# Filler matmuls on the tensor engine at the start of the two gated FFNs and of the SGU mixer

A Trainium2 kernel in raw Bass, reviewed for correctness before it was run.

## The reference

~~~python
import math
import jax, jax.numpy as jnp
from jax import lax
import numpy as np
D_MODEL = 1024
BATCH = 1
SEQ = 512
DEPTH = 1
HEAD_DIM = 64
N_Q_HEADS = 8
N_KV_HEADS = 2
GQA_GROUP = N_Q_HEADS // N_KV_HEADS
D_ATTN = N_Q_HEADS * HEAD_DIM
D_KV = N_KV_HEADS * HEAD_DIM
N_CONV_GROUPS = 8
D_CONV = D_MODEL - D_ATTN
D_MIX = D_ATTN + D_CONV
D_IN = D_ATTN + 2 * D_KV + 3 * D_CONV
WINDOW = 128
BLOCK = 128
CONV_WIDTH = 3
D_FF = 2816
ROPE_THETA = 10000.0
EPS = 1e-6
N_MOD = 6
def rms_norm(x, g):
    xf = x.astype(jnp.float32)
    y = xf * lax.rsqrt(jnp.mean(xf * xf, axis=-1, keepdims=True) + EPS)
    return (y * g.astype(jnp.float32)).astype(x.dtype)
def causal_dwconv3(x, w, b=None):
    s = x.shape[1]
    xp = jnp.pad(x, ((0, 0), (CONV_WIDTH - 1, 0), (0, 0)))
    y = xp[:, 0:s] * w[0] + xp[:, 1:s + 1] * w[1] + xp[:, 2:s + 2] * w[2]
    if b is not None:
        y = y + b
    return y
def rope(x, positions):
    half = HEAD_DIM // 2
    inv_freq = ROPE_THETA ** (-jnp.arange(0, half, dtype=jnp.float32) / half)
    ang = positions.astype(jnp.float32)[..., None] * inv_freq
    cos = jnp.cos(ang)[:, :, None, :]
    sin = jnp.sin(ang)[:, :, None, :]
    xf = x.astype(jnp.float32)
    x1, x2 = xf[..., :half], xf[..., half:]
    out = jnp.concatenate([x1 * cos - x2 * sin, x2 * cos + x1 * sin], axis=-1)
    return out.astype(x.dtype)
def sliding_window_attention(q, k, v, sinks):
    bsz, s = q.shape[0], q.shape[1]
    nb = s // BLOCK
    qb = q.reshape(bsz, nb, BLOCK, N_KV_HEADS, GQA_GROUP, HEAD_DIM)
    kb = k.reshape(bsz, nb, BLOCK, N_KV_HEADS, HEAD_DIM)
    vb = v.reshape(bsz, nb, BLOCK, N_KV_HEADS, HEAD_DIM)
    pad = ((0, 0), (1, 0), (0, 0), (0, 0), (0, 0))
    keys = jnp.concatenate([jnp.pad(kb, pad)[:, :-1], kb], axis=2)
    vals = jnp.concatenate([jnp.pad(vb, pad)[:, :-1], vb], axis=2)
    scores = jnp.einsum('bnqhgd,bnkhd->bnhgqk', qb, keys).astype(jnp.float32)
    scores = scores * (1.0 / math.sqrt(HEAD_DIM))
    qi = jnp.arange(BLOCK)[:, None]
    kj = jnp.arange(2 * BLOCK)[None, :]
    diff = qi + BLOCK - kj
    band = (diff >= 0) & (diff < WINDOW)
    blk = jnp.arange(nb)[:, None, None]
    valid = band[None] & ((blk > 0) | (kj[None] >= BLOCK))
    scores = jnp.where(valid[None, :, None, None], scores, -1e30)
    sink = sinks.astype(jnp.float32).reshape(1, 1, N_KV_HEADS, GQA_GROUP, 1, 1)
    sink = jnp.broadcast_to(sink, scores.shape[:-1] + (1,))
    probs = jax.nn.softmax(jnp.concatenate([scores, sink], axis=-1), axis=-1)[..., :-1]
    out = jnp.einsum('bnhgqk,bnkhd->bnqhgd', probs.astype(v.dtype), vals)
    return out.reshape(bsz, s, D_ATTN)
def first_inputs(seed: int = 0) -> dict:
    key = jax.random.key(seed)
    ks = jax.random.split(key, 20)
    f32 = jnp.float32
    nrm = lambda k, shape, scale: (jax.random.normal(k, shape, f32) * scale)
    gain = lambda k, shape: 1.0 + 0.05 * jax.random.normal(k, shape, f32)
    L = DEPTH
    return {
        "x": jax.random.normal(ks[0], (BATCH, SEQ, D_MODEL), f32),
        "c": jax.random.normal(ks[1], (BATCH, D_MODEL), f32),
        "positions": jnp.arange(SEQ, dtype=jnp.int32)[None, :]
                     + jax.random.randint(ks[2], (BATCH, 1), 0, 4096, dtype=jnp.int32),
        "ada_w": nrm(ks[3], (L, D_MODEL, N_MOD * D_MODEL), 0.5 * D_MODEL ** -0.5),
        "ada_b": nrm(ks[4], (L, N_MOD * D_MODEL), 0.02),
        "norm1_g": gain(ks[5], (L, D_MODEL)),
        "w_in": nrm(ks[6], (L, D_MODEL, D_IN), D_MODEL ** -0.5),
        "b_in": nrm(ks[7], (L, D_IN), 0.02),
        "conv_w": nrm(ks[8], (L, CONV_WIDTH, D_CONV), CONV_WIDTH ** -0.5),
        "attn_sinks": nrm(ks[9], (L, N_Q_HEADS), 0.5),
        "out_norm_attn_g": gain(ks[10], (L, D_ATTN)),
        "out_norm_conv_g": gain(ks[11], (L, D_CONV)),
        "w_o": nrm(ks[12], (L, D_MIX, D_MODEL), D_MIX ** -0.5),
        "norm2_g": gain(ks[13], (L, D_MODEL)),
        "w_up": nrm(ks[14], (L, D_MODEL, 2 * D_FF), D_MODEL ** -0.5),
        "ffn_conv_w": nrm(ks[15], (L, CONV_WIDTH, D_FF), CONV_WIDTH ** -0.5),
        "ffn_conv_b": nrm(ks[16], (L, D_FF), 0.02),
        "w_down": nrm(ks[17], (L, D_FF, D_MODEL), D_FF ** -0.5),
        "final_norm_g": gain(ks[18], (D_MODEL,)),
    }
def first_block(x, c, positions, ada_w, ada_b, norm1_g, w_in, b_in, conv_w, attn_sinks,
              out_norm_attn_g, out_norm_conv_g, w_o, norm2_g, w_up, ffn_conv_w,
              ffn_conv_b, w_down, final_norm_g):
    bsz, s, _ = x.shape
    c_act = jax.nn.silu(c)
    for l in range(DEPTH):
        mod = c_act @ ada_w[l] + ada_b[l]
        sh1, sc1, g1, sh2, sc2, g2 = [m[:, None, :] for m in jnp.split(mod, N_MOD, axis=-1)]
        h = rms_norm(x, norm1_g[l]) * (1.0 + sc1) + sh1
        proj = h @ w_in[l] + b_in[l]
        q, k, v, gb, gc, xs = jnp.split(
            proj, np.cumsum([D_ATTN, D_KV, D_KV, D_CONV, D_CONV]).tolist(), axis=-1)
        q = rope(q.reshape(bsz, s, N_Q_HEADS, HEAD_DIM), positions)
        k = rope(k.reshape(bsz, s, N_KV_HEADS, HEAD_DIM), positions)
        v = v.reshape(bsz, s, N_KV_HEADS, HEAD_DIM)
        y_attn = sliding_window_attention(q, k, v, attn_sinks[l])
        y_conv = gc * causal_dwconv3(gb * xs, conv_w[l])
        y = jnp.concatenate([rms_norm(y_attn, out_norm_attn_g[l]),
                             rms_norm(y_conv, out_norm_conv_g[l])], axis=-1)
        x = x + g1 * (y @ w_o[l])
        h = rms_norm(x, norm2_g[l]) * (1.0 + sc2) + sh2
        u = h @ w_up[l]
        gate, val = u[..., :D_FF], u[..., D_FF:]
        f = jax.nn.silu(causal_dwconv3(gate, ffn_conv_w[l], ffn_conv_b[l])) * val
        x = x + g2 * (f @ w_down[l])
    return rms_norm(x, final_norm_g)
DEPTH_2 = 2
N_MIXERS = 2
CHUNK = 64
RMS_EPS = 1e-6
RWKV_HEAD = 64
RWKV_HEADS = D_MODEL // RWKV_HEAD
DECAY_LORA = max(32, int(round(1.8 * D_MODEL ** 0.5 / 32)) * 32)
A_LORA = max(32, int(round(1.8 * D_MODEL ** 0.5 / 32)) * 32)
GATE_LORA = max(32, int(round(0.6 * D_MODEL ** 0.8 / 32)) * 32)
GN_EPS = 64e-5
N_SHIFT_MIX = 6
SGU_BLOCK = 128
D_SGU = D_MODEL
SGU_GROUPS = 8
SGU_GROUP_DIM = D_SGU // SGU_GROUPS
LN_EPS = 1e-5
D_FF_2 = -(-8 * D_MODEL // (3 * 256)) * 256
N_A = (DEPTH_2 + 1) // N_MIXERS + (0 if N_MIXERS == 2 else 0)
N_B = DEPTH_2 // N_MIXERS
def _rmsnorm(x, g):
    x32 = x.astype(jnp.float32)
    y = x32 * lax.rsqrt(jnp.mean(x32 * x32, axis=-1, keepdims=True) + RMS_EPS)
    return (y * g.astype(jnp.float32)).astype(x.dtype)
def _token_shift(x):
    return jnp.pad(x[:, :-1], ((0, 0), (1, 0), (0, 0)))
def _rwkv7_scan(r, w, k, v, a, b):
    B, T, H, N = r.shape
    def step(S, inp):
        r_t, w_t, k_t, v_t, a_t, b_t = inp
        sa = jnp.einsum('bhij,bhj->bhi', S, a_t)
        S = (S * w_t[:, :, None, :]
             + sa[..., None] * b_t[:, :, None, :]
             + v_t[..., None] * k_t[:, :, None, :])
        y = jnp.einsum('bhij,bhj->bhi', S, r_t)
        return S, y
    xs = tuple(jnp.moveaxis(t, 1, 0) for t in (r, w, k, v, a, b))
    S0 = jnp.zeros((B, H, N, N), jnp.float32)
    _, y = lax.scan(step, S0, xs)
    return jnp.moveaxis(y, 0, 1)
def _rwkv7_time_mix(x, mix, w_rkv, w0, w1, w2, a0, a1, a2, g1, g2,
                    k_k, k_a, r_k, gn_w, gn_b, w_o):
    B, T, D = x.shape
    H, N = RWKV_HEADS, RWKV_HEAD
    f32 = jnp.float32
    xx = _token_shift(x) - x
    xs = x[None] + xx[None] * mix[:, None, None, :]
    r, k, v = jnp.einsum('cbtd,cde->cbte', xs[:3], w_rkv)
    xw, xa, xg = xs[3], xs[4], xs[5]
    w_raw = (w0 + jnp.tanh(xw @ w1) @ w2).astype(f32)
    w_log = -jax.nn.softplus(-w_raw) - 0.5
    decay = jnp.exp(-jnp.exp(w_log))
    a = jax.nn.sigmoid(a0 + (xa @ a1) @ a2)
    g = jax.nn.sigmoid(xg @ g1) @ g2
    heads = lambda t: t.reshape(B, T, H, N).astype(f32)
    kk = heads(k * k_k)
    kk = kk / jnp.maximum(jnp.sqrt(jnp.sum(kk * kk, axis=-1, keepdims=True)), 1e-12)
    k = k * (1.0 + (a - 1.0) * k_a)
    r_h, k_h, v_h, a_h = heads(r), heads(k), heads(v), heads(a)
    y = _rwkv7_scan(r_h, decay.reshape(B, T, H, N), k_h, v_h, -kk, kk * a_h)
    mu = jnp.mean(y, axis=-1, keepdims=True)
    var = jnp.mean(jnp.square(y - mu), axis=-1, keepdims=True)
    y = (y - mu) * lax.rsqrt(var + GN_EPS)
    y = y * gn_w.reshape(H, N).astype(f32) + gn_b.reshape(H, N).astype(f32)
    y = y + jnp.sum(r_h * k_h * r_k.astype(f32), axis=-1, keepdims=True) * v_h
    y = y.reshape(B, T, D).astype(x.dtype)
    return (y * g) @ w_o
def _sgu_mixer(x, w_in, b_in, ln_w, ln_b, ws, bs, w_out):
    B, T, D = x.shape
    h = jax.nn.gelu(x @ w_in + b_in, approximate=False)
    u, v = jnp.split(h, 2, axis=-1)
    v32 = v.astype(jnp.float32)
    mu = jnp.mean(v32, axis=-1, keepdims=True)
    var = jnp.mean(jnp.square(v32 - mu), axis=-1, keepdims=True)
    v = ((v32 - mu) * lax.rsqrt(var + LN_EPS) * ln_w.astype(jnp.float32)
         + ln_b.astype(jnp.float32)).astype(x.dtype)
    n_blk = T // SGU_BLOCK
    vb = v.reshape(B, n_blk, SGU_BLOCK, SGU_GROUPS, SGU_GROUP_DIM)
    chunk_id = jnp.arange(SGU_BLOCK) // CHUNK
    mask = chunk_id[None, :] <= chunk_id[:, None]
    ws_m = jnp.where(mask[None], ws, jnp.zeros((), ws.dtype))
    s = jnp.einsum('gij,bnjgc->bnigc', ws_m, vb) + bs.T[None, None, :, :, None]
    s = s.reshape(B, T, D_SGU)
    return (u * s) @ w_out
def _swiglu(x, w_gate, w_up, w_down):
    return (jax.nn.silu(x @ w_gate) * (x @ w_up)) @ w_down
def second_inputs(seed: int = 0) -> dict:
    key = jax.random.key(seed)
    ks = jax.random.split(key, 32)
    D = D_MODEL
    nrm = lambda k, shape, scale: jax.random.normal(k, shape, jnp.float32) * scale
    return {
        "x": nrm(ks[0], (BATCH, SEQ, D), 1.0),
        "norm_gains": 1.0 + nrm(ks[1], (DEPTH_2, 4, D), 0.1),
        "rwkv_mix": jax.random.uniform(ks[2], (N_A, N_SHIFT_MIX, D), jnp.float32),
        "rwkv_w_rkv": nrm(ks[3], (N_A, 3, D, D), D ** -0.5),
        "rwkv_w0": jax.random.uniform(ks[4], (N_A, D), jnp.float32, -6.5, -1.5),
        "rwkv_w1": nrm(ks[5], (N_A, D, DECAY_LORA), D ** -0.5),
        "rwkv_w2": nrm(ks[6], (N_A, DECAY_LORA, D), 0.5 * DECAY_LORA ** -0.5),
        "rwkv_a0": nrm(ks[7], (N_A, D), 0.1),
        "rwkv_a1": nrm(ks[8], (N_A, D, A_LORA), D ** -0.5),
        "rwkv_a2": nrm(ks[9], (N_A, A_LORA, D), 0.5 * A_LORA ** -0.5),
        "rwkv_g1": nrm(ks[10], (N_A, D, GATE_LORA), D ** -0.5),
        "rwkv_g2": nrm(ks[11], (N_A, GATE_LORA, D), GATE_LORA ** -0.5),
        "rwkv_k_k": 0.85 + nrm(ks[12], (N_A, D), 0.05),
        "rwkv_k_a": 1.0 + nrm(ks[13], (N_A, D), 0.05),
        "rwkv_r_k": -0.04 + nrm(ks[14], (N_A, RWKV_HEADS, RWKV_HEAD), 0.02),
        "rwkv_gn_w": 1.0 + nrm(ks[15], (N_A, D), 0.1),
        "rwkv_gn_b": nrm(ks[16], (N_A, D), 0.02),
        "rwkv_w_o": nrm(ks[17], (N_A, D, D), D ** -0.5),
        "sgu_w_in": nrm(ks[18], (N_B, D, 2 * D_SGU), D ** -0.5),
        "sgu_b_in": nrm(ks[19], (N_B, 2 * D_SGU), 0.02),
        "sgu_ln_w": 1.0 + nrm(ks[20], (N_B, D_SGU), 0.1),
        "sgu_ln_b": nrm(ks[21], (N_B, D_SGU), 0.02),
        "sgu_ws": nrm(ks[22], (N_B, SGU_GROUPS, SGU_BLOCK, SGU_BLOCK), SGU_BLOCK ** -0.5),
        "sgu_bs": 1.0 + nrm(ks[23], (N_B, SGU_GROUPS, SGU_BLOCK), 0.1),
        "sgu_w_out": nrm(ks[24], (N_B, D_SGU, D), D_SGU ** -0.5),
        "ffn_w_gate": nrm(ks[25], (DEPTH_2, D, D_FF_2), D ** -0.5),
        "ffn_w_up": nrm(ks[26], (DEPTH_2, D, D_FF_2), D ** -0.5),
        "ffn_w_down": nrm(ks[27], (DEPTH_2, D_FF_2, D), D_FF_2 ** -0.5),
    }
def second_block(x, norm_gains,
              rwkv_mix, rwkv_w_rkv, rwkv_w0, rwkv_w1, rwkv_w2, rwkv_a0, rwkv_a1, rwkv_a2,
              rwkv_g1, rwkv_g2, rwkv_k_k, rwkv_k_a, rwkv_r_k, rwkv_gn_w, rwkv_gn_b, rwkv_w_o,
              sgu_w_in, sgu_b_in, sgu_ln_w, sgu_ln_b, sgu_ws, sgu_bs, sgu_w_out,
              ffn_w_gate, ffn_w_up, ffn_w_down):
    for i in range(DEPTH_2):
        j = i // N_MIXERS
        h = _rmsnorm(x, norm_gains[i, 0])
        if i % N_MIXERS == 0:
            h = _rwkv7_time_mix(h, rwkv_mix[j], rwkv_w_rkv[j], rwkv_w0[j], rwkv_w1[j],
                                rwkv_w2[j], rwkv_a0[j], rwkv_a1[j], rwkv_a2[j], rwkv_g1[j],
                                rwkv_g2[j], rwkv_k_k[j], rwkv_k_a[j], rwkv_r_k[j],
                                rwkv_gn_w[j], rwkv_gn_b[j], rwkv_w_o[j])
        else:
            h = _sgu_mixer(h, sgu_w_in[j], sgu_b_in[j], sgu_ln_w[j], sgu_ln_b[j],
                           sgu_ws[j], sgu_bs[j], sgu_w_out[j])
        x = x + _rmsnorm(h, norm_gains[i, 1])
        h = _rmsnorm(x, norm_gains[i, 2])
        h = _swiglu(h, ffn_w_gate[i], ffn_w_up[i], ffn_w_down[i])
        x = x + _rmsnorm(h, norm_gains[i, 3])
    return x
def setup_inputs(seed=0):
    out = dict(first_inputs(seed))
    for name, value in second_inputs(seed + 1).items():
        if name != "x":
            out[name + "_2"] = value
    return out
def reference(
    x, c, positions, ada_w, ada_b, norm1_g, w_in, b_in, conv_w, attn_sinks, out_norm_attn_g,
    out_norm_conv_g, w_o, norm2_g, w_up, ffn_conv_w, ffn_conv_b, w_down, final_norm_g,
    norm_gains_2, rwkv_mix_2, rwkv_w_rkv_2, rwkv_w0_2, rwkv_w1_2, rwkv_w2_2, rwkv_a0_2,
    rwkv_a1_2, rwkv_a2_2, rwkv_g1_2, rwkv_g2_2, rwkv_k_k_2, rwkv_k_a_2, rwkv_r_k_2, rwkv_gn_w_2,
    rwkv_gn_b_2, rwkv_w_o_2, sgu_w_in_2, sgu_b_in_2, sgu_ln_w_2, sgu_ln_b_2, sgu_ws_2, sgu_bs_2,
    sgu_w_out_2, ffn_w_gate_2, ffn_w_up_2, ffn_w_down_2,
):
    x = first_block(
        x, c, positions, ada_w, ada_b, norm1_g, w_in, b_in, conv_w, attn_sinks, out_norm_attn_g,
        out_norm_conv_g, w_o, norm2_g, w_up, ffn_conv_w, ffn_conv_b, w_down, final_norm_g,
    )
    return second_block(
        x, norm_gains_2, rwkv_mix_2, rwkv_w_rkv_2, rwkv_w0_2, rwkv_w1_2, rwkv_w2_2, rwkv_a0_2,
        rwkv_a1_2, rwkv_a2_2, rwkv_g1_2, rwkv_g2_2, rwkv_k_k_2, rwkv_k_a_2, rwkv_r_k_2,
        rwkv_gn_w_2, rwkv_gn_b_2, rwkv_w_o_2, sgu_w_in_2, sgu_b_in_2, sgu_ln_w_2, sgu_ln_b_2,
        sgu_ws_2, sgu_bs_2, sgu_w_out_2, ffn_w_gate_2, ffn_w_up_2, ffn_w_down_2,
    )
_drawn_inputs = setup_inputs
def setup_inputs(seed=0):
    import zlib
    import numpy as np
    out = dict(_drawn_inputs(seed))
    spreads = {}
    factors = {'attn_sinks': 3.502, 'ffn_conv_b': 6.948, 'sgu_b_in_2': 4.075, 'sgu_ln_b_2': 7.987}
    for name, (base, spread) in spreads.items():
        noise = np.random.default_rng([zlib.crc32(name.encode()), seed]).standard_normal(out[name].shape)
        drawn = base * np.exp(spread * noise) if base else spread * noise
        out[name] = __import__('jax').numpy.asarray(drawn.astype(out[name].dtype))
    for name, factor in factors.items():
        out[name] = (out[name] * factor).astype(out[name].dtype)
    return out
~~~

## The kernel before

This version passed the check below.

Parts that the change does not touch are left out, as marked.

~~~python
from contextlib import ExitStack
import numpy as np
import concourse.bass as bass
from concourse import mybir
F32 = mybir.dt.float32
F32R = mybir.dt.float32r
I32 = mybir.dt.int32
ALU = mybir.AluOpType
ACT = mybir.ActivationFunctionType
AX_X = mybir.AxisListType.X
P = 128
T = 512
D = 1024
KD = D // P
NT = T // P
DFF = 2816
KF = DFF // P
HALF = KF // 2
HD = 64
NQ, NKV = 8, 2
DA = NQ * HD
KA = DA // P
RAW = 4
EPS = 1e-6
TWO_PI = 2 * np.pi
# ... lines 26 to 28 left out
ROUND = float(1.5 * 2 ** 23)
MASKED = -1e30
# ... lines 31 to 50 left out
def wait(eng, sem, value):
    if isinstance(value, int) and value <= 0:
        return
    eng.wait_ge(sem, value)
# ... lines 55 to 59 left out
def tile_at(t, k):
    if isinstance(k, int):
        return t[:, k, :]
    return t[:, bass.ds(k, 1), :].rearrange("p a n -> p (a n)")
def cols_at(t, start, n):
    return t[:, start:start + n] if isinstance(start, int) else t[:, bass.ds(start, n)]
def col_at(t, k):
    if isinstance(k, int):
        return t[:, k:k + 1]
    return t[:, bass.ds(k, 1)]
def build(nc, A, out):
    ctx = ExitStack()
    def sb(name, shape, dt=F32):
        return ctx.enter_context(nc.sbuf_tensor(name, shape, dt))
    def sem(name):
        return ctx.enter_context(nc.semaphore(name))
# ... lines 76 to 81 left out
    ident = sb("ident", [P, P])
    ones = sb("ones", [P, P])
    tmp = sb("tmp", [P, 3, T])
    sq = sb("sq", [P, 2, T])
# ... lines 86 to 91 left out
    bank = [ctx.enter_context(nc.psum_tensor(f"bank{i}", [P, T], F32)) for i in range(8)]
    NORM_BANK, ADA_BANKS = 4, (7, 6, 6)
# ... lines 94 to 128 left out
    VB = -(-n_vec // P)
    vecs = sb("vecs", [P, VB * P])
    def v(name, k=0):
        return col_at(vecs, col[name] + k)
    landed = [sem(f"raw{s}_landed") for s in range(RAW)]
    hi_ready, lo_ready = sem("hi_ready"), sem("lo_ready")
    unit_done, ada_done, ada_pool_done = sem("unit_done"), sem("ada_done"), sem("ada_pool_done")
    n_units = [0, 0]
    def raw_unit(at, kts):
        return raw[:, at.raw_slot, 0:kts * P]
    def load(sp, at, parts, freed):
        if freed is not None:
            wait(sp, *freed)
        for dst, src in parts:
            sp.dma_start(dst, src).then_inc(landed[at.raw_slot], 16)
    def unit_parts(at, w, ks, cols):
        k0, kts = ks
        src = cols_at(w[k0 * P:(k0 + kts) * P, :], *cols).rearrange("(k p) n -> p k n", p=P)
        return [(raw[:, at.raw_slot, 0:kts * P].rearrange("p (k n) -> p k n", n=P), src)]
    def split_hi(act, at, kts=KD):
        act.wait_ge(landed[at.raw_slot], landed_at(at))
        wait(act, unit_done, at.plus(-2).count)
        act.activation(whi[:, at.slot, 0:kts * P], raw_unit(at, kts), ACT.Copy).then_inc(hi_ready, 1)
    def split_lo(dve, at, kts=KD):
        dve.wait_ge(landed[at.raw_slot], landed_at(at))
        dve.wait_ge(hi_ready, at.count)
        dve.tensor_tensor(wlo[:, at.slot, 0:kts * P], raw_unit(at, kts),
                          whi[:, at.slot, 0:kts * P].bitcast(F32), ALU.subtract).then_inc(lo_ready, 1)
    def unit_products(pe, at, kts, dst, rhs_hi, rhs_lo, first, last, k_ready=None, ks=None,
                      k_done=None):
        ks = range(kts) if ks is None else ks
        if ks[0] == 0:
            pe.wait_ge(lo_ready, at.count)
        for k in ks:
            if k_ready is not None:
                k_ready(k)
            hi, lo = (w[:, at.slot, k * P:(k + 1) * P] for w in (whi, wlo))
            pe.matmul(dst, hi, rhs_hi(k), start=first and k == 0, stop=False)
            pe.matmul(dst, hi, rhs_lo(k), start=False, stop=False)
            mm = pe.matmul(dst, lo, rhs_hi(k), start=False, stop=last and k == kts - 1)
            if k_done is not None and k < kts - 1:
                mm.then_inc(k_done, 1)
        if ks[-1] == kts - 1:
            mm.then_inc(unit_done, 1)
    sq_ready, acc_step, sum_step = count("sq_ready"), count("acc_step"), count("sum_step")
    var_ready, std_ready, rstd_ready = count("var_ready"), count("std_ready"), count("rstd_ready")
    tmp_ready, nhi_ready, h_ready = count("tmp_ready"), count("nhi_ready"), count("h_ready")
    x_ready, x_added = count("x_ready"), count("x_added")
    class Norm:
        def __init__(self, src, n, ready, eps=EPS, rstd_=None, var_=None, slots=None):
            self.src, self.n, self.ready, self.eps, self.slots = src, n, ready, eps, slots
            self.rstd = rstd[:, :] if rstd_ is None else rstd_
            self.var = var[:, :] if var_ is None else var_
            self.sq0, self.acc0 = sq_ready.claim(n), acc_step.claim(0 if slots else n - 2)
            self.sum0, self.var0, self.std0, self.rstd0 = (
                c.claim(1) for c in (sum_step, var_ready, std_ready, rstd_ready))
        def act_slot_free(self, act, k):
            if not isinstance(k, int):
                act.wait_ge(acc_step.sem, k + (self.acc0 - 1))
            elif k >= 2:
                act.wait_ge(acc_step.sem, self.acc0 + max(1, k - 2))
            else:
                wait(act, sum_step.sem, self.sum0)
        def act_square(self, act, k):
            self.ready(act, k)
            if self.slots is None:
                self.act_slot_free(act, k)
            act.activation(self.slots[k] if self.slots else sq[:, k % 2, :], self.src(k), ACT.Square)\
               .then_inc(sq_ready.sem, 1)
        def act_square_of(self, act, src, parity):
            act.activation(sq[:, parity, :], src, ACT.Square).then_inc(sq_ready.sem, 1)
        def act_squares(self, act):
            for k in range(self.n):
                self.act_square(act, k)
        def pool_add(self, pool, k):
            if k == 1:
                wait(pool, sum_step.sem, self.sum0)
            pool.wait_ge(sq_ready.sem, self.sq0 + k + 1)
            wait(pool, acc_step.sem, self.acc0 + k - 1)
            pool.tensor_tensor(sq_sum[:, :], sq[:, 0, :] if k == 1 else sq_sum[:, :], sq[:, k % 2, :], ALU.add)\
                .then_inc(acc_step.sem, 1)
        def pool_sum(self, pool):
            for k in range(1, self.n - 1):
                self.pool_add(pool, k)
        def act_root(self, act):
            act.wait_ge(var_ready.sem, self.var0 + 1)
            act.activation(self.var, self.var, ACT.Sqrt).then_inc(std_ready.sem, 1)
        def pe_sums(self, pe):
            wait(pe, var_ready.sem, self.var0)
            if self.slots is not None:
                for k in range(self.n):
                    pe.wait_ge(sq_ready.sem, self.sq0 + k + 1)
                    mm = pe.matmul(bank[NORM_BANK][:, :], ones[:, :], self.slots[k], start=k == 0, stop=k == self.n - 1)
                mm.then_inc(sum_step.sem, 1)
                return
            pe.wait_ge(acc_step.sem, self.acc0 + self.n - 2)
            pe.matmul(bank[NORM_BANK][:, :], ones[:, :], sq_sum[:, :], start=True, stop=False)
            pe.wait_ge(sq_ready.sem, self.sq0 + self.n)
            pe.matmul(bank[NORM_BANK][:, :], ones[:, :], sq[:, (self.n - 1) % 2, :], start=False, stop=True)\
              .then_inc(sum_step.sem, 1)
        def dve_mean(self, dve):
# ... lines 230 to 238 left out
    class Split:
# ... lines 240 to 264 left out
        def act(self, act):
            self.free(act)
            for k in range(self.n):
                act.wait_ge(tmp_ready.sem, self.t0 + k + 1)
                act.activation(self.hi(k), tmp[:, (self.t0 + k) % 3, :], ACT.Identity,
                               bias=0.0 if self.shift is None else self.shift(k))\
                   .then_inc(nhi_ready.sem, 1)
        def pe_ready(self, pe):
            return lambda k: pe.wait_ge(h_ready.sem, self.h0 + k + 1)
    class Halves:
        def __init__(self, src, n, gains, dst_hi, dst_lo, ready, free=None):
            self.src, self.n, self.gains, self.ready, self.free = src, n, gains, ready, free
            self.hi, self.lo = dst_hi, dst_lo
            self.hi0, self.h0 = nhi_ready.claim(n), h_ready.claim(n)
        def act_hi(self, act, k):
            self.ready(act, k)
            if k == 0 and self.free is not None:
                act.wait_ge(*self.free)
            act.activation(self.hi(k), self.src(k), ACT.Identity, scale=self.gains(k)).then_inc(nhi_ready.sem, 1)
        def dve_lo(self, dve, k):
            dve.wait_ge(nhi_ready.sem, self.hi0 + k + 1)
            dve.scalar_tensor_tensor(self.lo(k), self.src(k), self.gains(k), self.hi(k).bitcast(F32),
                                     ALU.mult, ALU.subtract).then_inc(h_ready.sem, 1)
        def pe_ready(self, pe):
            return lambda k: pe.wait_ge(h_ready.sem, self.h0 + k + 1)
    w_in, w_o, ada_w = (A[n].rearrange("a k n -> (a k) n") for n in ("w_in", "w_o", "ada_w"))
    N_IN, N_O = 18, KD
    EARLY = 2 * KD
# ... lines 293 to 315 left out
    for n in range(2):
        first.append(At(len(seq) + n, u_next + n))
    IN0 = {"q": 0, "k": 4, "v": 5, "conv": 6}
    def in_columns(u):
        if u < 6:
# ... lines 321 to 325 left out
    for kind, n, at in seq:
        slot_count[at.raw_slot] += 32 if kind == "in" and n < 4 else 16
        fixed[at.c] = slot_count[at.raw_slot]
    def landed_at(at):
# ... lines 330 to 364 left out
    def sbs(stage, name, shape, dt=F32):
        return stage.enter_context(nc.sbuf_tensor(name, shape, dt))
# ... lines 367 to 404 left out
    VEC_PLAN = []
# ... lines 406 to 414 left out
    LAST_ROWS = n_vec - (VB - 1) * P
# ... lines 416 to 428 left out
    def pool_setup(pool):
        pool.memset(ident[:, :], 0.0).then_inc(const_ready, 1)
        pool.memset(ones[:, :], 1.0).then_inc(const_ready, 1)
        pool.memset(rot[:, :], 0.0).then_inc(const_ready, 1)
        pool.memset(mask[:, :], 0.0).then_inc(const_ready, 1)
# ... lines 434 to 448 left out
    CONSTS = 10
    def pe_setup(pe):
# ... lines 451 to 454 left out
        pe.matmul(bank[2][:, :], ones[0:1, :], pos_f[:, :], start=True, stop=True)
        pe.matmul(bank[3][:, 0:NQ], ones[0:1, :], sinks_row[:, :], start=True, stop=True).then_inc(small_out, 1)
        pe.wait_ge(x_landed, 16 * NT)
        for k in range(KD):
# ... lines 459 to 467 left out
    def act_setup(act):
# ... lines 469 to 471 left out
        act.wait_ge(vec_turned, 1)
        act.activation(vecs[:, 0:n_vec], bank[5][:, 0:n_vec], ACT.Copy).then_inc(vecs_ready, 1)
    def dve_positions(dve):
        dve.wait_ge(small_landed, 48)
# ... lines 476 to 494 left out
    ANGLES = 16
# ... lines 496 to 502 left out
    ADA_BATCH = [(0, 2), (2, 4), (4, 6)]
# ... lines 504 to 547 left out
    def scaled_gain(dve, name, scale):
        g0 = gain_ready.claim(1)
        dve.scalar_tensor_tensor(gain[:, :], mod[:, scale * KD:(scale + 1) * KD], 1.0,
                                 vecs[:, col[name]:col[name] + KD], ALU.add, ALU.mult).then_inc(gain_ready.sem, 1)
        dve.wait_ge(gain_ready.sem, g0 + 1)
    def mod_col(part):
# ... lines 554 to 560 left out
    N_PRE = 6
# ... lines 562 to 567 left out
    STEPS = [(2 * jj + js, n) for jj in range(2) for n in range(NT) for js in range(2)]
    SC, PT, PV, MIX = (3, 4), 7, 5, (0, 1, 2)
# ... lines 570 to 738 left out
    KS = (N_IN - N_PRE) * KD // len(STEPS)
# ... lines 740 to 776 left out
    def pe_out_unit(pe, u):
# ... lines 778 to 780 left out
        for n, (half, k0) in enumerate(((half_cv, KA), (half_at, 0))):
            dst = bank[2 * (u % 2) + n][:, :]
            for k in range(k0, k0 + half.n):
                if u == 0:
                    pe.wait_ge(h_ready.sem, half.h0 + k - k0 + 1)
                w_hi, w_lo = (w[:, at.slot, k * P:(k + 1) * P] for w in (whi, wlo))
                pe.matmul(dst, w_hi, h_hi[:, k, :], start=k == k0, stop=False)
                pe.matmul(dst, w_hi, h_lo[:, k, :], start=False, stop=False)
                mm = pe.matmul(dst, w_lo, h_hi[:, k, :], start=False, stop=k == k0 + half.n - 1)
        mm.then_inc(unit_done, 1)
    def act_mixer1(act):
# ... lines 792 to 811 left out
        act_values(act, len(STEPS) - 1)
        for half, norm in ((half_cv, norm_cv), (half_at, norm_at)):
            for k in range(half.n):
                half.act_hi(act, k)
            norm.act_squares(act)
        norm_cv.act_root(act)
# ... lines 818 to 823 left out
    def dve_mixer1(dve):
# ... lines 825 to 841 left out
        for i in range(len(STEPS)):
            for u in ended(i):
                dve_in(dve, u)
            if i + 1 < len(STEPS):
                dve_softmax_a(dve, i + 1)
                dve_softmax_b(dve, i + 1)
        for half in (half_cv, half_at):
            for k in range(half.n):
                half.dve_lo(dve, k)
        norm_cv.dve_mean(dve)
        norm_at.dve_mean(dve)
# ... lines 853 to 878 left out
    half_cv = Halves(lambda k: y_cv[:, k, :], 4, lambda k: v("gcv", k), lambda k: h_hi[:, KA + k, :],
                     lambda k: h_lo[:, KA + k, :], norm_cv.ready, (unit_done, N_IN))
    half_at = Halves(lambda k: y_at[:, k, :], KA, lambda k: v("ga", k), lambda k: h_hi[:, k, :],
                     lambda k: h_lo[:, k, :], norm_at.ready)
    mixer1.close()
    g_copied, taps, conv_c, s_act = (count(n) for n in ("g_copied", "taps", "conv_c", "s_act"))
# ... lines 885 to 887 left out
    N_UP, N_DOWN = KF // 2, KD // 2
    class Residual:
# ... lines 890 to 902 left out
        def add(self, dve, k):
            dve.wait_ge(x_step.sem, self.s0 + k + 1)
            dve.tensor_tensor(x[:, k, :], x[:, k, :], tmp[:, k % 3, :], ALU.add).then_inc(x_new.sem, 1)
        def ready(self, eng, k):
            eng.wait_ge(x_new.sem, self.x0 + k + 1)
    class Lead:
        def __init__(self, res, gains, hi, lo, norm):
            self.res, self.norm = res, norm
            self.half = Halves(x_tile, KD, gains, hi, lo, res.ready)
        def dve(self, dve):
            for k in range(KD):
# ... lines 914 to 916 left out
                if k >= 2:
                    self.half.dve_lo(dve, k - 2)
            self.res.add(dve, KD - 1)
            self.half.dve_lo(dve, KD - 2)
            self.half.dve_lo(dve, KD - 1)
        def act(self, act):
            for k in range(KD):
                self.half.act_hi(act, k)
                self.norm.act_square(act, k)
    class FFN:
        def __init__(self, tag, at0, before, gains, shift, w_gate, w_up, w_down, conv, out_gains, final=False):
            self.at0, self.conv, self.final = at0, conv, final
            self.w_gate, self.w_up, self.w_down = w_gate, w_up, w_down
            self.at1 = at0.plus(2 * KF)
# ... lines 931 to 933 left out
            self.f_lo = sbs(mem, f"f_lo{tag}", [P, KF, T], F32R)
            if conv:
                self.gbuf = sbs(mem, "gbuf", [P, 2, T + 2])
            with ExitStack() as part:
                h_hi = sbs(part, f"fh_hi{tag}", [P, KD, T], F32R)
                h_lo = sbs(part, f"fh_lo{tag}", [P, KD, T], F32R)
            if not conv:
                self.o = sbs(mem, f"fo{tag}", [P, KD, T])
            mem.close()
            self.h_hi, self.h_lo = h_hi, h_lo
            hi, lo = lambda k: h_hi[:, k, :], lambda k: h_lo[:, k, :]
            if conv:
                self.norm = Norm(x_tile, KD, before)
                self.split = Split(x_tile, KD, gains, shift, hi, lo, lambda eng: None)
                self.pe_ready = self.split.pe_ready
            else:
                self.norm = Norm(x_tile, KD, before.ready)
                self.lead = Lead(before, gains, hi, lo, self.norm)
                self.pe_ready = self.lead.half.pe_ready
            self.c0 = {c: c.claim(n) for c, n in (
                (g_copied, KF), (taps, 2 * KF), (conv_c, KF), (s_act, KF), (ft_ready, KF), (fhi_ready, KF),
                (f_ready, KF), (o_ready, KD), (g_scaled, 0 if conv else KF), (s_scaled, 0 if conv else KF))}
            if not conv:
                self.norm_o = Norm(lambda k: tile_at(self.o, k), KD, self.o_tile_ready)
                self.res = Residual(lambda k: self.o[:, k, :], out_gains)
                self.ready = self.res.ready
            else:
                self.ready = self.o_tile_ready
                self.norm_o = Norm(lambda k: tile_at(x, k), KD, self.o_tile_ready)
                self.out_gate = out_gains
        def o_tile_ready(self, eng, k):
            eng.wait_ge(o_ready.sem, k + (self.c0[o_ready] + 1))
        def at_up(self, i, k):
            return At(self.at0.c + k, self.at0.u + k, 4, i) if not isinstance(i, int) else self.at0.plus(4 * i + k)
        def at_down(self, i, k):
            return At(self.at1.c + k, self.at1.u + k, 4, i) if not isinstance(i, int) else self.at1.plus(4 * i + k)
        def sp(self, sp):
            def up(i, last):
                for k in range(4):
                    at = self.at_up(i, k)
                    w = (self.w_gate, self.w_up)[k % 2]
                    load(sp, at, unit_parts(at, w, (0, KD), (i * 2 * P + k // 2 * P, P)),
                         (lo_ready, at.plus(-RAW).count))
            def down(i, last):
                for k in range(4):
                    at = self.at_down(i, k)
                    load(sp, at, unit_parts(at, self.w_down, (k % 2 * HALF, HALF), (i * 2 * P + k // 2 * P, P)),
                         (lo_ready, at.plus(-RAW).count))
            loop(sp, N_UP, up)
            loop(sp, N_DOWN, down)
        def pe(self, pe):
            c = self.c0
            if self.conv:
                self.norm.pe_sums(pe)
            def up(i, last):
                for q in range(2):
                    p = i * 2 + q
                    if not isinstance(i, int) or p >= 2:
                        pe.wait_ge(ft_ready.sem, p + (c[ft_ready] - 1))
                    for g in range(2):
                        ready = self.pe_ready(pe) if isinstance(i, int) and i + q + g == 0 else None
                        unit_products(pe, self.at_up(i, 2 * q + g), KD, bank[2 * q + g][:, :],
                                      lambda k: self.h_hi[:, k, :], lambda k: self.h_lo[:, k, :], True, True, ready)
                        if ready is not None and not self.conv:
                            self.norm.pe_sums(pe)
            def down(i, last):
                for q in range(2):
                    o = i * 2 + q
                    if not isinstance(i, int) or o >= 2:
                        pe.wait_ge(o_ready.sem, o + (c[o_ready] - 1))
                        if not self.conv:
                            pe.wait_ge(sq_ready.sem, o + (self.norm_o.sq0 - 1))
                    for g in range(2):
                        ready = None
                        if isinstance(i, int) and i + q == 0:
                            ready = lambda k, g=g: pe.wait_ge(f_ready.sem, c[f_ready] + g * HALF + k + 1)
                        unit_products(pe, self.at_down(i, 2 * q + g), HALF, bank[q][:, :],
                                      lambda k: self.f_hi[:, g * HALF + k, :], lambda k: self.f_lo[:, g * HALF + k, :],
                                      g == 0, g == 1, ready)
            loop(pe, N_UP, up)
            loop(pe, N_DOWN, down)
            self.norm_o.pe_sums(pe)
        def act(self, act):
            c = self.c0
            if self.conv:
                self.norm.act_root(act)
                self.split.act(act)
            else:
                self.lead.act(act)
            acc, ft = sq, tmp
            def up(i, last):
                kts = HALF if last else KD
                for q in range(2):
                    p = i * 2 + q
                    far = q == 1
                    gate, up_ = self.at_up(i, 2 * q), self.at_up(i, 2 * q + 1)
                    split_hi(act, gate.plus(2), HALF if last and far else KD)
                    if not self.conv and isinstance(p, int) and p == 0:
                        self.norm.act_root(act)
                    if self.conv:
                        act.wait_ge(unit_done, gate.count)
                        if not isinstance(i, int) or p >= 2:
                            act.wait_ge(conv_c.sem, p + (c[conv_c] - 1))
                        act.activation(self.gbuf[:, q, 2:T + 2], bank[2 * q][:, :], ACT.Copy)\
                           .then_inc(g_copied.sem, 1)
                    split_hi(act, up_.plus(2), HALF if last and far else KD)
                    if self.conv:
                        act.wait_ge(conv_c.sem, p + (c[conv_c] + 1))
                        act.activation(acc[:, q, :], acc[:, q, :], ACT.Silu,
                                       bias=col_at(vecs, p + col["ffn_cb"])).then_inc(s_act.sem, 1)
                    else:
                        act.wait_ge(g_scaled.sem, p + (c[g_scaled] + 1))
# ... lines 1046 to 1048 left out
            def down(i, last):
                for q in range(2):
                    o = i * 2 + q
                    lagging = self.conv and not (isinstance(o, int) and o == 0)
                    if lagging:
                        self.o_tile_ready(act, o - 1)
                        self.norm_o.act_slot_free(act, o - 1)
                    for g in range(2):
                        at = self.at_down(i, 2 * q + g)
                        ends = last and q == 1
                        if not (ends and self.final):
                            split_hi(act, at.plus(2), KD if ends else HALF)
                    if lagging:
                        self.norm_o.act_square_of(act, tile_at(x, o - 1), 1 - q)
                    if not self.conv:
                        act.wait_ge(unit_done, at.count)
                        act.activation(tile_at(self.o, o), bank[q][:, :], ACT.Copy).then_inc(o_ready.sem, 1)
                        self.norm_o.act_slot_free(act, o)
                        self.norm_o.act_square_of(act, bank[q][:, :], q)
                if last and self.conv:
                    self.norm_o.act_square(act, KD - 1)
            loop(act, N_UP, up)
            loop(act, N_DOWN, down)
            self.norm_o.act_root(act)
        def dve(self, dve):
            c = self.c0
            acc, ft = sq, tmp
            if self.conv:
                dve.memset(self.gbuf[:, :, 0:2], 0.0).then_inc(gpad_ready, 1)
                dve.wait_ge(gpad_ready, 1)
            if self.conv:
                self.norm.dve_rstd(dve)
                self.split.dve(dve)
            else:
                self.lead.dve(dve)
            def up(i, last):
                for q in range(2):
                    p = i * 2 + q
                    later = not isinstance(i, int) or p >= 2
                    gate, up_ = self.at_up(i, 2 * q), self.at_up(i, 2 * q + 1)
                    split_lo(dve, gate.plus(2), HALF if last and q == 1 else KD)
                    if self.conv:
                        dve.wait_ge(g_copied.sem, p + (c[g_copied] + 1))
                        if later:
                            dve.wait_ge(ft_ready.sem, p + (c[ft_ready] - 1))
                        b, t0 = self.gbuf[:, q, :], p * 2 + c[taps]
                        w = lambda n: col_at(vecs, p + (col["ffn_cw"] + n * KF))
                        a = acc[:, q, :]
                        dve.tensor_scalar(a, b[:, 0:T], w(0), None, ALU.mult).then_inc(taps.sem, 1)
# ... lines 1098 to 1101 left out
                    else:
                        if isinstance(p, int) and p == 0:
                            self.norm.dve_rstd(dve)
                        dve.wait_ge(unit_done, gate.count)
                        if later:
                            dve.wait_ge(ft_ready.sem, p + (c[ft_ready] - 1))
                        dve.tensor_tensor(acc[:, q, :], bank[2 * q][:, :], rstd[:, :], ALU.mult)\
                           .then_inc(g_scaled.sem, 1)
                    split_lo(dve, up_.plus(2), HALF if last and q == 1 else KD)
                    if self.conv:
                        dve.wait_ge(s_act.sem, p + (c[s_act] + 1))
                    else:
# ... lines 1114 to 1122 left out
            def down(i, last):
                for q in range(2):
                    for g in range(2):
                        at = self.at_down(i, 2 * q + g)
                        ends = last and q == 1
                        if not (ends and self.final):
                            split_lo(dve, at.plus(2), KD if ends else HALF)
                    if self.conv:
                        o = i * 2 + q
                        dve.wait_ge(unit_done, at.count)
# ... lines 1133 to 1135 left out
            loop(dve, N_DOWN, down)
            if not self.conv:
                self.norm_o.dve_rstd(dve)
            if self.final:
# ... lines 1140 to 1165 left out
    W_LORA, A_LORA, G_LORA = A["rwkv_w1_2"].shape[2], A["rwkv_a1_2"].shape[2], A["rwkv_g1_2"].shape[2]
    G_REST = G_LORA - P
    CH, NCH = 64, T // 64
# ... lines 1169 to 1186 left out
    N_LOW = W_LORA + A_LORA + G_LORA
# ... lines 1188 to 1197 left out
    LORA_MIX = (3, 4, 5)
# ... lines 1199 to 1310 left out
    GN_EPS = 64e-5
    DECAY = -float(np.exp(-0.5))
    LEVELS = (2, 4, 8, 16, 32)
# ... lines 1314 to 1322 left out
    AR = sbs(bm, "AR", [P, NT, 2, P])
    B_t = sbs(bm, "B_t", [P, T])
    K_t = sbs(bm, "K_t", [P, T])
    AU = sbs(bm, "AU", [P, NT, 2, P])
# ... lines 1327 to 1329 left out
    MT = sbs(bm, "MT", [P, 2, NT, CH])
    MTb = sbs(bm, "MTb", [P, 2, NT, CH])
    XT = sbs(bm, "XT", [P, 2, NT, CH])
    X = sbs(bm, "X", [P, 2, NT, CH])
    Z = sbs(bm, "Z", [P, 2, NT, CH])
    RB = sbs(bm, "RB", [P, 2, NT, CH])
    AK = sbs(bm, "AK", [P, 2, NT, CH])
    RK = sbs(bm, "RK", [P, 2, NT, CH])
    XAU = sbs(bm, "XAU", [P, 2, NT, P])
    GT = sbs(bm, "GT", [P, NCH, 2, CH])
    HP = sbs(bm, "HP", [P, NCH, CH])
    RH = sbs(bm, "RH", [P, T])
    S = sbs(bm, "S", [P, NCH, CH])
# ... lines 1343 to 1409 left out
    MASKS = 7 + 2 * 3 + 6 * 6
    REGION_FREE = lambda eng: eng.wait_ge(unit_done, at_rkv(2, KD - 1).count)
# ... lines 1412 to 1423 left out
    M_BANK = (2, 3, 0, 1)
    half = lambda b: by_tile(bank[b][:, 0:NT * CH])
    X_BANK = (4, 3)
    Y_BANK = (6, 5)
# ... lines 1428 to 1970 left out
    class Project:
        def __init__(self, mem, at0, w, hi, lo, y_split, gains):
# ... lines 1973 to 1977 left out
            self.res = Residual(lambda k: self.o[:, k, :], gains)
            self.ready = self.res.ready
        def sp(self, sp, outs=range(KD)):
            for o in outs:
# ... lines 1982 to 2026 left out
    uv = sbs(gu, "uv", [P, 2 * KD, T])
    v_tk = sbs(gu, "v_tk", [P, NT, D])
    ws_in = sbs(gu, "ws_in", [P, KD, P])
    wsT = sbs(gu, "wsT", [P, KD, P])
    bs_row = sbs(gu, "bs_row", [1, KD * P])
    bs = sbs(gu, "bs", [P, KD, P])
    LN_EPS = 1e-5
    gs_landed, wsT_done, wsT_ready, bs_done, bs_ready = (sem(n) for n in (
        "gs_landed", "wsT_done", "wsT_ready", "bs_done", "bs_ready"))
    uv_ready, mean_done, v_centred, v_scaled, vn_ready = (sem(n) for n in (
        "uv_ready", "mean_done", "v_centred", "v_scaled", "vn_ready"))
    vt_done, vt_ready, s_done, s_biased = (sem(n) for n in ("vt_done", "vt_ready", "s_done", "s_biased"))
    us_ready, us_hi, us_split = sem("us_ready"), sem("us_hi"), sem("us_split")
    norm_g = Norm(x_tile, KD, ffn1.ready)
    lead_g = Lead(ffn1.res, gains_of(4), lambda k: gh_hi[:, k, :], lambda k: gh_lo[:, k, :], norm_g)
    uv_scaled = sem("uv_scaled")
    norm_v = Norm(lambda k: uv[:, KD + k, :], KD, lambda eng, k: eng.wait_ge(v_centred, k + 1), eps=LN_EPS,
                  slots=[v_tk[:, k // 2, k % 2 * T:(k % 2 + 1) * T] for k in range(KD)])
    at_g0 = ffn1.end
    at_g = lambda i, k: at_g0.plus(4 * i + k) if isinstance(i, int) else At(at_g0.c + k, at_g0.u + k, 4, i)
    w_gu = A["sgu_w_in_2"].rearrange("a k n -> (a k) n")
    N_GU = 2 * KD // 4
    out_gu = Project(o_gu, at_g0.plus(2 * KD), A["sgu_w_out_2"].rearrange("a k n -> (a k) n"), gh_hi, gh_lo,
                     lambda eng, k: eng.wait_ge(us_split, k + 1), gains_of(5))
    gu.close()
    def sp_gate(sp):
        def body(i, last):
            for k in range(4):
                at = at_g(i, k)
                load(sp, at, unit_parts(at, w_gu, (0, KD), (i * 4 * P + k * P, P)), (lo_ready, at.plus(-RAW).count))
        body(0, False)
        sp.wait_ge(unit_done, ffn1.end.u)
        ffn1.ready(sp, KD - 1)
        sp.dma_start(ws_in[:, :, :], A["sgu_ws_2"].rearrange("a g i j -> i (a g) j")).then_inc(gs_landed, 16)
        sp.dma_start(bs_row[:, :], A["sgu_bs_2"].rearrange("a g i -> a (g i)")).then_inc(gs_landed, 16)
        with sp.Fori(1, N_GU) as i:
            body(i, False)
    def pe_gate(pe):
        def body(i, last):
            for k in range(4):
                if not isinstance(i, int) or i:
                    pe.wait_ge(uv_scaled, i * 4 + (k - 3))
                ready = lead_g.half.pe_ready(pe) if isinstance(i, int) and i + k == 0 else None
                unit_products(pe, at_g(i, k), KD, bank[k][:, :], lambda k: gh_hi[:, k, :], lambda k: gh_lo[:, k, :],
                              True, True, ready)
                if ready is not None:
                    norm_g.pe_sums(pe)
        body(0, False)
        pe.wait_ge(gs_landed, 32)
        for h in range(2):
            for g in range(KD // 2):
                tr = pe.transpose(bank[5 + h][:, g * P:(g + 1) * P], ws_in[:, h * (KD // 2) + g, :], ident[:, :])
            tr.then_inc(wsT_done, 1)
        for h in range(2):
            b = (7, 4)[h]
            if h:
                pe.wait_ge(var_ready.sem, norm_g.var0 + 1)
            pe.matmul(bank[b][:, :], ones[0:1, :], bs_row[:, h * T:(h + 1) * T], start=True, stop=True)\
              .then_inc(bs_done, 1)
        with pe.Fori(1, N_GU) as i:
            body(i, False)
        for k in range(KD):
            pe.wait_ge(uv_ready, KD + k + 1)
            if k == 0:
                pe.wait_ge(wsT_ready, 2)
            mm = pe.matmul(bank[5][:, :], ones[:, :], uv[:, KD + k, :], start=k == 0, stop=k == KD - 1)
        mm.then_inc(mean_done, 1)
        norm_v.pe_sums(pe)
        for k in range(KD + 1):
            if k < KD:
                pe.wait_ge(vn_ready, k + 1)
                wait(pe, vt_ready, k - 1)
                for t in range(NT):
                    tr = pe.transpose(bank[k % 2][:, t * P:(t + 1) * P], uv[:, KD + k, t * P:(t + 1) * P], ident[:, :])
                tr.then_inc(vt_done, 1)
            if k:
                g = k - 1
                pe.wait_ge(vt_ready, g + 1)
                wait(pe, s_biased, g - 1)
                for t in range(NT):
                    mm = pe.matmul(bank[2 + g % 2][:, t * P:(t + 1) * P], v_tk[:, t, g * P:(g + 1) * P], wsT[:, g, :],
                                   start=True, stop=True)
                mm.then_inc(s_done, 1)
        out_gu.pe(pe)
    def act_gate(act):
        lead_g.act(act)
        def body(i, last):
            for k in range(4):
                split_hi(act, at_g(i, k).plus(2))
                if isinstance(i, int) and i + k == 0:
                    norm_g.act_root(act)
                act.wait_ge(uv_scaled, i * 4 + (k + 1))
                act.activation(tile_at(uv, i * 4 + k), tmp[:, k % 2, :], ACT.Gelu,
                               bias=col_at(vecs, i * 4 + (col["sgu_b"] + k))).then_inc(uv_ready, 1)
        body(0, False)
        for h in range(2):
# ... lines 2123 to 2146 left out
    def dve_gate(dve):
        lead_g.dve(dve)
        def body(i, last):
            for k in range(4):
                split_lo(dve, at_g(i, k).plus(2))
                if isinstance(i, int) and i + k == 0:
                    norm_g.dve_rstd(dve)
                dve.wait_ge(unit_done, at_g(i, k).count)
                if not isinstance(i, int) or k >= 2:
                    dve.wait_ge(uv_ready, i * 4 + (k - 1))
                dve.tensor_tensor(tmp[:, k % 2, :], bank[k][:, :], rstd[:, :], ALU.mult).then_inc(uv_scaled, 1)
# ... lines 2158 to 2197 left out
    def pe_out(pe):
        for k in range(KD):
            ffn2.ready(pe, k)
            h, n = divmod(k, KD // 2)
            for t in range(NT):
# ... lines 2203 to 2221 left out
    N_ADD = 4
# ... lines 2223 to 2295 left out
_INS = ["x", "c", "positions", "ada_w", "ada_b", "norm1_g", "w_in", "b_in", "conv_w", "attn_sinks",
# ... lines 2297 to 2301 left out
ROPE_THETA = 10000.0
def kernel(**inputs):
# ... lines 2304 to 2310 left out
    arrays["inv_freq"] = _np.tile(inv.astype(_np.float32), P // half).reshape(P, 1)
    nc = _bacc.Bacc("TRN2", target_bir_lowering=False, num_devices=1)
    A = {name: nc.dram_tensor(f"in_{name}_dram", a.shape, _mybir.dt.from_np(a.dtype), kind="ExternalInput").ap()
         for name, a in arrays.items()}
    out = nc.dram_tensor("out_0_dram", (1, T, D), F32, kind="ExternalOutput").ap()
# ... lines 2316 to 2320 left out
~~~

## The change

Each of these phases begins with the tensor engine idle while the lead-in makes the first halves tile by tile, so the PE clock can fall back to half rate. The change issues seven throwaway matmuls into a spare PSUM bank before the first weight unit, then one more before each later `h_ready` wait of that unit. They multiply the constant `ones` tile by the resident `vecs` tile, signal no semaphore, and leave the real accumulation groups alone. The real products should then start at the warm clock.

~~~diff
--- before.py
+++ after.py
@@ -169,12 +169,22 @@
             if k_done is not None and k < kts - 1:
                 mm.then_inc(k_done, 1)
         if ks[-1] == kts - 1:
             mm.then_inc(unit_done, 1)
+    WARM_BANK = 7
+    def keep_warm(pe, n):
+        for _ in range(n):
+            pe.matmul(bank[WARM_BANK][:, :], ones[:, :], vecs[:, 0:T], start=True, stop=True)
     sq_ready, acc_step, sum_step = count("sq_ready"), count("acc_step"), count("sum_step")
     var_ready, std_ready, rstd_ready = count("var_ready"), count("std_ready"), count("rstd_ready")
     tmp_ready, nhi_ready, h_ready = count("tmp_ready"), count("nhi_ready"), count("h_ready")
     x_ready, x_added = count("x_ready"), count("x_added")
+    def warm_ready(pe, ready):
+        def k_ready(k):
+            if k:
+                keep_warm(pe, 1)
+            ready(k)
+        return k_ready
     class Norm:
         def __init__(self, src, n, ready, eps=EPS, rstd_=None, var_=None, slots=None):
             self.src, self.n, self.ready, self.eps, self.slots = src, n, ready, eps, slots
             self.rstd = rstd[:, :] if rstd_ is None else rstd_
@@ -990,9 +1000,14 @@
                     p = i * 2 + q
                     if not isinstance(i, int) or p >= 2:
                         pe.wait_ge(ft_ready.sem, p + (c[ft_ready] - 1))
                     for g in range(2):
-                        ready = self.pe_ready(pe) if isinstance(i, int) and i + q + g == 0 else None
+                        ready = None
+                        if isinstance(i, int) and i + q + g == 0:
+                            ready = self.pe_ready(pe)
+                            if not self.conv:
+                                keep_warm(pe, 7)
+                                ready = warm_ready(pe, ready)
                         unit_products(pe, self.at_up(i, 2 * q + g), KD, bank[2 * q + g][:, :],
                                       lambda k: self.h_hi[:, k, :], lambda k: self.h_lo[:, k, :], True, True, ready)
                         if ready is not None and not self.conv:
                             self.norm.pe_sums(pe)
@@ -2065,9 +2080,12 @@
         def body(i, last):
             for k in range(4):
                 if not isinstance(i, int) or i:
                     pe.wait_ge(uv_scaled, i * 4 + (k - 3))
-                ready = lead_g.half.pe_ready(pe) if isinstance(i, int) and i + k == 0 else None
+                ready = None
+                if isinstance(i, int) and i + k == 0:
+                    keep_warm(pe, 7)
+                    ready = warm_ready(pe, lead_g.half.pe_ready(pe))
                 unit_products(pe, at_g(i, k), KD, bank[k][:, :], lambda k: gh_hi[:, k, :], lambda k: gh_lo[:, k, :],
                               True, True, ready)
                 if ready is not None:
                     norm_g.pe_sums(pe)
~~~

## The check

The check is the build for the chip, then a run in the instruction-level simulator with its race detector on. The run must end, and the outputs must be finite and agree with the reference within bounds. The ways it can end:

A. it passes
B. a data race: two accesses to the same memory (SBUF, PSUM or DRAM) that nothing orders, a PSUM bank conflict among them
C. a semaphore race: a wait that different increments can meet, or an increment or clear that is not ordered with a wait and can change what the wait sees
D. deadlock or hang: instructions wait on each other for ever, whether the build finds the cycle, the simulator stops, or the run times out
E. NaN or inf turns up in an output or on the way
F. wrong values: finite, but they differ from the reference by more than the check allows
G. a read of memory that was never written or still holds another tile's data, or an access out of bounds
H. the build refuses the kernel: no space, an operand or instruction that the hardware rules do not allow, or a check of the builder such as low-precision accumulation
I. the chip stops the program with an error

## The review, before the run

**Scope.** `keep_warm` runs at three sites: `FFN.pe` with `conv` false (presumably `ffn1` and `ffn2`) and `pe_gate` `body(0)`. Each site issues 7 matmuls, then one for each k = 1..7, so 14 per site and 42 in all. Every one writes `bank[7][:, :]` and reads `ones[:, :]` and `vecs[:, 0:T]`.

**Semaphores.** The filler matmuls carry no `then_inc`, so `unit_done`, `sum_step` and `h_ready` keep their counts. `warm_ready` still calls `ready(k)` for every k, including 0. The test `if ready is not None` still triggers `pe_sums` on the same trips. No wait is added, so no new cycle is possible.

**Accumulation state.** Fillers fall between k steps of the open group in `bank[0]`. The Trainium skill's PSUM page says a starting matmul clears written-bits only in its own bank, so `bank[0]` keeps its partial sum. `start=True` on each filler means that bank 7's old contents do not matter.

**Bank 7 before and after.**
- FFN up uses banks 0–3, FFN down uses 0–1, and norms use 4.
- In the gate, bank 7 takes the `bs` row at `b = (7, 4)[h]`. That matmul follows `body(0)` on the same in-order engine and has `start=True`, so it overwrites the filler result.
- The copy of `bs` out of bank 7 feeds the biased products. `s_biased` and `us_split` gate the output projection, so that read is over before `ffn2` fills the bank again.
- Before `ffn1`, the RWKV readers of bank 7 are not shown. The projection consumes every y tile and its norm sums wait on every square, so an unordered reader is unlikely.

**Operand ordering.** `ones` is memset at setup. `vecs` is copied by ScalarE at setup, and the PE has since waited on many later ScalarE results. Both are permanent tiles, so no alias is expected. Dtype and shape match the existing norm sums: fp32 [128,128] by fp32 [128,512] into one bank.

**Operand contents: the place that deserves the least trust.** The tile is `vecs = sb("vecs", [P, VB * P])` with `VB = -(-n_vec // P)`. The only full-partition write shown is `act.activation(vecs[:, 0:n_vec], bank[5][:, 0:n_vec], ACT.Copy)`.

Counting 128-wide columns in the first block:
- `ada_b` 48, `norm1_g` 8, `b_in` 18, `conv_w` 12
- the two output gains 8, `norm2_g` 8
- `ffn_conv_w` 66, `ffn_conv_b` 22, `final_norm_g` 8

That makes 198. In the second block:
- gains 64, mix 48
- seven RWKV vectors of 8, which is 56
- `sgu_b_in` 16, SGU layer norm 16

That makes 200, for a total near 398. So VB is 4, the tile is exactly 512 wide, and `vecs[:, 0:T]` is in bounds. If `ada_b` were kept elsewhere, the count would be 350 and VB 3, and the slice would run past the tile.

With 398, columns 398..511 are outside the copy. `LAST_ROWS = n_vec - (VB - 1) * P` is then 14, which suggests that the last block is turned from 14 rows only. If `vecs` also stages the rows, only partitions 0..13 of those columns receive data. No shown memset covers them; `pool_setup` shows `ident`, `ones`, `rot` and `mask`. Earlier users index real columns through `col[...]`, so none touched the tail.

The first filler at `ffn1` therefore appears to read about 114 never-written columns, which the simulator holds as NaN. The sum over partitions puts NaN in bank 7, columns 398..511. That result is never consumed, so outputs would stay right if nothing checks the read. A simulator that checks reads or intermediate values stops there.

Two things could save it: a hidden memset of `vecs`, or tolerance of NaN in a discarded product.

**Numerics.** Real products are untouched, so wrong finite values are very unlikely.

Chances: A 28, B 4, C 1, D 1, E 22, F 1, G 40, H 2, I 1.

Forecast: G.

## The result

The version read memory that it had not written, or went out of bounds.

~~~text
RuntimeError: Attempt to read data for sbuf tensor vecs (id: 20) accessed memory that's partially uninitialized
~~~

## The repair

A later version passed the same check. Against the failing version:

~~~diff
--- before.py
+++ after.py
@@ -167,19 +167,19 @@
             pe.matmul(dst, hi, rhs_lo(k), start=False, stop=False)
             mm = pe.matmul(dst, lo, rhs_hi(k), start=False, stop=last and k == kts - 1)
             if k_done is not None and k < kts - 1:
                 mm.then_inc(k_done, 1)
         if ks[-1] == kts - 1:
             mm.then_inc(unit_done, 1)
     WARM_BANK = 7
     def keep_warm(pe, n):
         for _ in range(n):
-            pe.matmul(bank[WARM_BANK][:, :], ones[:, :], vecs[:, 0:T], start=True, stop=True)
+            pe.matmul(bank[WARM_BANK][:, 0:3 * P], ones[:, :], vecs[:, 0:3 * P], start=True, stop=True)
     sq_ready, acc_step, sum_step = count("sq_ready"), count("acc_step"), count("sum_step")
     var_ready, std_ready, rstd_ready = count("var_ready"), count("std_ready"), count("rstd_ready")
     tmp_ready, nhi_ready, h_ready = count("tmp_ready"), count("nhi_ready"), count("h_ready")
     x_ready, x_added = count("x_ready"), count("x_added")
     def warm_ready(pe, ready):
         def k_ready(k):
             if k:
                 keep_warm(pe, 1)
             ready(k)
@@ -999,19 +999,19 @@
                 for q in range(2):
                     p = i * 2 + q
                     if not isinstance(i, int) or p >= 2:
                         pe.wait_ge(ft_ready.sem, p + (c[ft_ready] - 1))
                     for g in range(2):
                         ready = None
                         if isinstance(i, int) and i + q + g == 0:
                             ready = self.pe_ready(pe)
                             if not self.conv:
-                                keep_warm(pe, 7)
+                                keep_warm(pe, 9)
                                 ready = warm_ready(pe, ready)
                         unit_products(pe, self.at_up(i, 2 * q + g), KD, bank[2 * q + g][:, :],
                                       lambda k: self.h_hi[:, k, :], lambda k: self.h_lo[:, k, :], True, True, ready)
                         if ready is not None and not self.conv:
                             self.norm.pe_sums(pe)
             def down(i, last):
                 for q in range(2):
                     o = i * 2 + q
                     if not isinstance(i, int) or o >= 2:
@@ -2077,19 +2077,19 @@
         with sp.Fori(1, N_GU) as i:
             body(i, False)
     def pe_gate(pe):
         def body(i, last):
             for k in range(4):
                 if not isinstance(i, int) or i:
                     pe.wait_ge(uv_scaled, i * 4 + (k - 3))
                 ready = None
                 if isinstance(i, int) and i + k == 0:
-                    keep_warm(pe, 7)
+                    keep_warm(pe, 9)
                     ready = warm_ready(pe, lead_g.half.pe_ready(pe))
                 unit_products(pe, at_g(i, k), KD, bank[k][:, :], lambda k: gh_hi[:, k, :], lambda k: gh_lo[:, k, :],
                               True, True, ready)
                 if ready is not None:
                     norm_g.pe_sums(pe)
         body(0, False)
         pe.wait_ge(gs_landed, 32)
         for h in range(2):
             for g in range(KD // 2):
~~~

## Which parts matter

Each of these was run through the same check:

- only the part of the repair at lines 176 to 176 (from `pe.matmul(bank[WARM_BANK][:, :], ones[:, :], vecs[:, 0:T], start=True,`) of the failing version: passed the check
- only the part of the repair at lines 1008 to 1008 (from `keep_warm(pe, 7)`) of the failing version: read memory that it had not written, or went out of bounds, as before
- only the part of the repair at lines 2086 to 2086 (from `keep_warm(pe, 7)`) of the failing version: read memory that it had not written, or went out of bounds, as before

## Why

The fault is the moving operand of `pe.matmul(bank[WARM_BANK][:, :], ones[:, :], vecs[:, 0:T], start=True, stop=True)`. The slice `vecs[:, 0:T]` is 512 columns wide. It takes its width from the PSUM bank, not from the part of `vecs` that holds data.

The tile is allocated as `vecs = sb("vecs", [P, VB * P])` with `VB = -(-n_vec // P)`, so its width is `n_vec` rounded up to a multiple of 128. The setup copy is `act.activation(vecs[:, 0:n_vec], bank[5][:, 0:n_vec], ACT.Copy)`, which stops at `n_vec`. Columns from `n_vec` to `VB * P` are padding, and no shown line fills them on all partitions.

The plan that sets `n_vec` is left out. Counting 128-wide vectors from the reference's inputs gives about 198 + 200 = 398. That makes `VB` 4, the tile 512 wide, and `vecs[:, 0:T]` the whole tile with about 114 padding columns. The exact number does not matter: any `n_vec` from 385 to 511 gives the same picture.

Columns 0..`n_vec`-1 are written at setup. Later users name real columns, as in `vecs[:, col[name]:col[name] + KD]` or `col_at(vecs, ...)`, so the padding does no harm. The first filler matmul then reads the whole width. The simulator finds written and unwritten bytes in one operand and stops: "Attempt to read data for sbuf tensor vecs (id: 20) accessed memory that's partially uninitialized". By code order the first such read should be at `ffn1`, since `at_g0 = ffn1.end` puts the gate later. The message does not name the site.

In the repair, only the line inside `keep_warm` matters. It reads `vecs[:, 0:3 * P]` and writes `bank[WARM_BANK][:, 0:3 * P]`. That is 384 columns, all below `n_vec`. The run with this part alone passed. It cures the read: the filler now takes only written data, and no check is bypassed. The narrower output follows from the narrower operand, and the runs do not separate the two halves of that line.

The two changes from `keep_warm(pe, 7)` to `keep_warm(pe, 9)` have nothing to do with the fault. Each alone failed as before. They bring the opening burst back to nearly the same length: 9 × 384 = 3456 streamed columns against 7 × 512 = 3584. The single fillers between k steps stay at 384 columns.

The evidence leaves some things open. It does not give the exact `n_vec`. It does not show whether the staging of the vectors left a few partitions of the padding columns written, as `LAST_ROWS = n_vec - (VB - 1) * P` hints. A memset of `vecs` at setup, ordered before the staging and the copy, should also work; not run.

## On a chip

Probably only the checker objects. Each filler uses `start=True`, signals nothing and lands in bank 7, whose shown later user also starts with `start=True`; the Trainium skill's PSUM page says such a matmul overwrites its outputs and clears written-bits only in its own bank and quadrants, so stray bits from the padding should reach no result. This rests on that page and the shown code; some users of bank 7 are left out, and nothing was run on a chip.

## The review in hindsight

The review was right in both the cause and the letter. The deciding step was to check the operand's contents as well as its ordering and bounds. It set the tile's width `VB * P` against the copy's width `n_vec`, counted the vectors from the reference, and concluded that "columns 398..511 are outside the copy". It also saw why the earlier code passed with the same tile: "Earlier users index real columns through `col[...]`, so none touched the tail."

It also separated the unused result from the read itself, which is where this check stops. The one weakness is the spread of the forecast: A kept 28, for a hidden memset or a NaN tolerated in a discarded product, and E kept 22, presumably for a NaN caught on the way and not at the read. The memset could not be excluded from the shown lines, so the doubt was fair. The simulator's refusal of the read settled both points: part of the operand was unwritten, and the read itself is checked.

## What to carry to other kernels

When a change reads a whole tile that earlier code read only by named columns, compare the read's extent with the extent of the writes, not with the allocation. Tiles rounded up to a multiple of 128 can have a tail that is never filled. A throwaway matmul whose result nobody uses is still checked for what it reads, so filler matmuls need fully written operands as much as real ones do.
